# A change to a kernel

A Trainium2 kernel in raw Bass. Each change is traced through the code before it is run; then its result is given, and at the end why.

## The inputs

From the reference program:

~~~python
D_MODEL = 1024
BATCH = 1
SEQ = 256
DEPTH = 2
GRID_W = 64
HEAD_DIM = 64
QB = 128
N_BRANCH = 4
BRANCH_W = 256
A_HEADS = 4
A_KV_HEADS = 2
B_HEADS = 4
NA_ROWS = 8
NA_COLS = 16
C_HEADS = 4
C_KV_HEADS = 2
WINDOW = 128
D_HEADS = 4
MLA_Q_RANK = 192
MLA_KV_RANK = 128
MLA_NOPE = 64
MLA_ROPE = 32
MLA_V = 64
D_FF = 4 * D_MODEL
ROPE_THETA = 10000.0
EPS = 1e-6
IN_SPLITS = (
    A_HEADS * HEAD_DIM, A_KV_HEADS * HEAD_DIM, A_KV_HEADS * HEAD_DIM,
    B_HEADS * HEAD_DIM, B_HEADS * HEAD_DIM, B_HEADS * HEAD_DIM,
    C_HEADS * HEAD_DIM, C_KV_HEADS * HEAD_DIM, C_KV_HEADS * HEAD_DIM,
    MLA_Q_RANK, MLA_KV_RANK, MLA_ROPE,
)
IN_W = sum(IN_SPLITS)
kernel_name = "hybrid_gated_parallel_encoder"
_drawn_inputs = setup_inputs
def setup_inputs(seed: int = 0) -> dict:
    key = jax.random.key(seed)
    ks = jax.random.split(key, 24)
    def nrm(k, shape, scale):
        return jax.random.normal(k, shape, jnp.float32) * scale
    D = D_MODEL
    return {
        "x": nrm(ks[0], (BATCH, SEQ, D), 1.0),
        "norm1_g": 1.0 + nrm(ks[1], (DEPTH, D), 0.05),
        "w_in": nrm(ks[2], (DEPTH, D, IN_W), D ** -0.5),
        "w_gate": nrm(ks[3], (DEPTH, D, N_BRANCH * D), D ** -0.5),
        "b_gate": nrm(ks[4], (DEPTH, N_BRANCH * D), 0.1),
        "a_q_norm_g": 1.0 + nrm(ks[5], (DEPTH, HEAD_DIM), 0.05),
        "a_k_norm_g": 1.0 + nrm(ks[6], (DEPTH, HEAD_DIM), 0.05),
        "b_rel_bias": nrm(ks[7], (DEPTH, B_HEADS, 2 * NA_ROWS - 1, 2 * NA_COLS - 1), 0.5),
        "c_sink": nrm(ks[8], (DEPTH, C_HEADS), 0.5),
        "d_q_norm_g": 1.0 + nrm(ks[9], (DEPTH, MLA_Q_RANK), 0.05),
        "d_kv_norm_g": 1.0 + nrm(ks[10], (DEPTH, MLA_KV_RANK), 0.05),
        "d_w_uq": nrm(ks[11], (DEPTH, MLA_Q_RANK, D_HEADS * (MLA_NOPE + MLA_ROPE)), MLA_Q_RANK ** -0.5),
        "d_w_ukv": nrm(ks[12], (DEPTH, MLA_KV_RANK, D_HEADS * (MLA_NOPE + MLA_V)), MLA_KV_RANK ** -0.5),
        "w_branch": nrm(ks[13], (DEPTH, N_BRANCH, BRANCH_W, D), BRANCH_W ** -0.5),
        "w_o": nrm(ks[14], (DEPTH, D, D), D ** -0.5),
        "norm2_g": 1.0 + nrm(ks[15], (DEPTH, D), 0.05),
        "w_ff1": nrm(ks[16], (DEPTH, D, D_FF), D ** -0.5),
        "w_ff2": nrm(ks[17], (DEPTH, D_FF, D), D_FF ** -0.5),
        "final_g": 1.0 + nrm(ks[18], (D,), 0.05),
    }
def setup_inputs(seed=0):
    import zlib
    import numpy as np
    out = dict(_drawn_inputs(seed))
    spreads = {}
    factors = {'b_gate': 4.381,
     'a_q_norm_g': 8.0,
     'a_k_norm_g': 8.0,
     'c_sink': 8.0,
     'd_q_norm_g': 8.0,
     'd_kv_norm_g': 6.391}
    for name, (base, spread) in spreads.items():
        noise = np.random.default_rng([zlib.crc32(name.encode()), seed]).standard_normal(out[name].shape)
        drawn = base * np.exp(spread * noise) if base else spread * noise
        out[name] = __import__('jax').numpy.asarray(drawn.astype(out[name].dtype))
    for name, factor in factors.items():
        out[name] = (out[name] * factor).astype(out[name].dtype)
    return out
~~~

## The kernel

This version passes the check below. Parts that the changes do not touch are left out, as marked.

~~~python
from contextlib import ExitStack
import numpy as np
import concourse.bass as bass
from concourse import mybir
F32 = mybir.dt.float32
F32R = mybir.dt.float32r
ALU = mybir.AluOpType
ACT = mybir.ActivationFunctionType
AX = mybir.AxisListType.X
P = 128
D = 1024
SEQ = 256
T = SEQ // P
KD = D // P
DEPTH = 2
GRID_W = 64
ROWS = SEQ // GRID_W
HD = 64
H = 4
NB = 4
NA_ROWS, NA_COLS = 8, 16
BIAS_ROW = 2 * NA_COLS - 1
WINDOW = 128
QR, KVR, ROPE = 192, 128, 32
DQ = HD + ROPE
D_FF = 4 * D
EPS = 1e-6
MASKED = -1e30
AQ, AK, AV, BQ, BK, BV, CQ, CK, CV, DCQ, DCKV, DKR, IN_W = np.cumsum(
    [0, 256, 128, 128, 256, 256, 256, 256, 128, 128, QR, KVR, ROPE]).tolist()
IN_N = 8
IN_C = IN_W // IN_N
GATE_N = 4 * NB
Y_AFTER = {3 * n + 6: n for n in range(NB - 1)}
FF_N = D_FF // 256
CHUNKS = [("in", j) for j in range(IN_N)]
# ... lines 37 to 44 left out
NC = len(CHUNKS)
POS = {name: c for c, name in enumerate(CHUNKS)}
RAW, RING = 2, 4
AHEAD = 3
WMAX = KD * IN_C
assert NC % RING == 0 and NC % RAW == 0
MLP_LOOP = POS["f1", 1]
MLP_TURNS = (FF_N - 2) // 2
W_JOBS = []
# ... lines 54 to 58 left out
W_AT = {job: k for k, job in enumerate(W_JOBS)}
HEADS = [(n, hh if n % 2 else (hh % 2) * 2 + hh // 2, hh // 2, hh % 2) for n in range(NB) for hh in range(H)]
NH = len(HEADS)
STEPS = POS["y", NB - 1] + 1
SCORES, SOFTMAX, TURN, VALUES, HEAD_OUT = 7, 8, 9, 10, 11
SPLIT_AT = [[s + AHEAD] for s in range(STEPS)]
SPLIT_AT[0:2] = [[], [AHEAD, AHEAD + 1]]
X_AT = {
    "aq": (6, 0), "ak": (6, 1), "bq": (7, 1), "bk": (8, 1), "cq": (9, 1), "ck": (10, 1),
    "lq": (11, 1), "lkv": (12, 1), "uq0": (15, 0), "uq1": (15, 1), "ukv0": (16, 0), "ukv1": (16, 1),
    "dq0": (18, 1), "dk0": (19, 0), "dq1": (19, 1), "dk1": (20, 0),
}
X_JOBS = list(X_AT)
X_STEP = {at: name for name, at in X_AT.items()}
NX = len(X_JOBS)
G1, G2, BG, GQ, GKV = 0, KD, 2 * KD, 2 * KD + NB * KD, 2 * KD + NB * KD + 2
NCOL = GKV + 1
VECTORS = {G1: KD, G2: KD, BG: NB * KD, GQ: 1, GQ + 1: 1, GKV: 1}
C_ID = 0
C_RA = C_ID + P
C_RD = C_RA + 2 * T * HD
C_DIST = C_RD + 2 * T * ROPE
C_WIN = C_DIST + T * SEQ
C_FLIP = C_WIN + GRID_W
C_N = C_FLIP + P
WARM = (6, 4, 2)
DVE_LINKS, POOL_LINKS = 50, 12
def constants():
    tok = np.arange(SEQ)
    def rot(pos, half):
        inv = np.power(np.float32(10000.0), -np.arange(half, dtype=np.float32) / np.float32(half))
        ang = (pos.astype(np.float32)[:, None] * inv).astype(np.float32).astype(np.float64)
        c, s = np.cos(ang).astype(np.float32), np.sin(ang).astype(np.float32)
        return np.concatenate([c, c], 1), np.concatenate([-s, s], 1)
    rc, rs = rot(tok // GRID_W, HD // 4)
    cc, cs = rot(tok % GRID_W, HD // 4)
    dc, ds = rot(tok, ROPE // 2)
    dist = np.abs(tok[:, None] - tok[None, :]).astype(np.float32)
    dist[dist > WINDOW] = -MASKED
    col = np.arange(P) % GRID_W
    first = np.clip(col[::-1] - NA_COLS // 2, 0, GRID_W - NA_COLS)[:, None]
    kc = np.arange(GRID_W)[None, :]
    window = np.where((kc >= first) & (kc < first + NA_COLS), 0.0, MASKED).astype(np.float32)
    def tiles(a):
        return a.reshape(T, P, -1).transpose(1, 0, 2).reshape(P, -1)
    parts = [np.eye(P, dtype=np.float32), tiles(np.concatenate([rc, cc], 1)), tiles(np.concatenate([rs, cs], 1)),
             tiles(dc), tiles(ds), tiles(dist), window, np.eye(P, dtype=np.float32)[::-1] * HD ** 0.5]
    table = np.ascontiguousarray(np.concatenate(parts, 1), dtype=np.float32)
    assert table.shape == (P, C_N)
    return table
def trunk_kernel(nc, x, norm1_g, w_in, w_gate, b_gate, a_q_norm_g, a_k_norm_g, b_rel_bias, c_sink,
                 d_q_norm_g, d_kv_norm_g, d_w_uq, d_w_ukv, w_branch, w_o, norm2_g, w_ff1, w_ff2, final_g,
                 table, out):
    ctx = ExitStack()
    with ctx:
        def sb(name, shape, dt=F32):
            return ctx.enter_context(nc.sbuf_tensor(name, shape, dt))
        def ps(name, shape):
            return ctx.enter_context(nc.psum_tensor(name, shape, F32))
        def sem(name):
            return ctx.enter_context(nc.semaphore(name))
        raw = sb("raw", [P, RAW, WMAX])
        w_hi = sb("w_hi", [P, RING, WMAX], F32R)
        w_lo = sb("w_lo", [P, RING, WMAX], F32R)
        xs = sb("xs", [P, T, D])
        act_hi = sb("act_hi", [P, KD, SEQ], F32R)
        act_lo = sb("act_lo", [P, KD, SEQ], F32R)
        qkv = sb("qkv", [P, T, IN_W])
        big = sb("big", [P, 8, 512])
        h = big[:, 0:4, :].rearrange("p a b -> p (a b)").rearrange("p (t d) -> p t d", t=T)
        relu = [big[:, 4 + b, :] for b in range(2)]
        sq = [big[:, 6 + b, :] for b in range(2)]
        bias = sb("bias", [P, H, T * SEQ])
        bias_flat = bias[:, :, :].rearrange("p a b -> p (a b)")
        qd = bias_flat[:, 0:T * H * DQ].rearrange("p (t h d) -> p t h d", t=T, h=H)
        kd = bias_flat[:, T * H * DQ:2 * T * H * DQ].rearrange("p (t h d) -> p t h d", t=T, h=H)
        part_hi = sb("part_hi", [P, 2, 2, SEQ], F32R)
        part_lo = sb("part_lo", [P, 2, 2, SEQ], F32R)
        qk_ab = sb("qk_ab", [P, 8, SEQ])
        qk_c = sb("qk_c", [P, 3, SEQ])
# ... lines 139 to 170 left out
        ntop = sb("ntop", [P, 2, T])
        psum_p = sb("psum_p", [P, 2, T])
        esink = sb("esink", [P, 2, T])
        rsum = sb("rsum", [P, 2, T])
        krot = sb("krot", [P, T, ROPE])
        ident = cst[:, C_ID:C_ID + P]
        cos_a, sin_a = (cst[:, C_RA + k * T * HD:C_RA + (k + 1) * T * HD].rearrange("p (t d) -> p t d", t=T)
                        for k in range(2))
        cos_d, sin_d = (cst[:, C_RD + k * T * ROPE:C_RD + (k + 1) * T * ROPE].rearrange("p (t d) -> p t d", t=T)
                        for k in range(2))
        dist = cst[:, C_DIST:C_DIST + T * SEQ]
        flip = cst[:, C_FLIP:C_FLIP + P]
        window = cst[:, C_WIN:C_WIN + GRID_W]
        bank_w = ps("bank_w", [P, 2, 512])
        bank_acc = ps("bank_acc", [P, 4, 512])
        bank_o = ps("bank_o", [P, 512])
        bank_x = ps("bank_x", [P, 512])
        turn_banks = [bank_o[:, :], bank_x[:, :], bank_acc[:, 0, :], bank_acc[:, 1, :]]
        landed = [sem(f"landed{r}") for r in range(RAW)]
        w_hi_ready = sem("w_hi_ready")
        w_lo_ready = sem("w_lo_ready")
        w_used = sem("w_used")
        x_landed = [sem(f"x_landed{t}") for t in range(T)]
        ident_landed = sem("ident_landed")
        cst_landed = sem("cst_landed")
        rows_landed = sem("rows_landed")
        d_rows_landed = sem("d_rows_landed")
        rows_clear = sem("rows_clear")
        rows_turned = sem("rows_turned")
        half_ready = sem("half_ready")
        x_ready = sem("x_ready")
        mean_ready = sem("mean_ready")
        rstd_ready = sem("rstd_ready")
        h_ready = sem("h_ready")
        h_right_ready = sem("h_right_ready")
        h_turned = sem("h_turned")
        h_hi_ready = sem("h_hi_ready")
# ... lines 208 to 239 left out
        mixed = sem("mixed")
        mix_hi_ready = sem("mix_hi_ready")
        mix_lo_ready = sem("mix_lo_ready")
        acc_done = sem("acc_done")
        relu_ready = sem("relu_ready")
        u_squared = sem("u_squared")
        u_hi_ready = sem("u_hi_ready")
        u_lo_ready = sem("u_lo_ready")
        dve_link = sem("dve_link")
        pool_link = sem("pool_link")
        final_g_landed = sem("final_g_landed")
        stored = sem("stored")
        def f32(ap):
            return ap.bitcast(F32)
        def chunk_cols(c):
            return WMAX if CHUNKS[c][0] == "in" else 2048
        def split_view(buf, c):
            return buf[:, c % RING, 0:chunk_cols(c)]
        def k_view(buf, c, k):
            return split_view(buf, c).rearrange("p (k n) -> p k n", k=k)
        def lo_count(l, c, g=0):
            return l * NC + 4 * g + (c + 1 + RAW)
        def used_count(l, c, g=0):
            return l * NC + 4 * g + (c + 1 + RING)
        block = ctx.enter_context(nc.Block())
        @block.sync
        def _(sp):
            for t in range(T):
                sp.dma_start(xs[:, t, :], x[0, t * P:(t + 1) * P, :]).then_inc(x_landed[t], 16)
            def halves(c, l, g=0):
                kind, i = CHUNKS[c]
                dst = raw[:, c % RAW, 0:chunk_cols(c)]
                if kind in ("in", "gate", "f1"):
                    w, n = {"in": (w_in, IN_C), "gate": (w_gate, 256), "f1": (w_ff1, 256)}[kind]
                    dst = dst.rearrange("p (k n) -> p k n", k=KD)
                    src = w.rearrange("l (k p) (c n) -> l c p k n", p=P, n=n)[bass.ds(l, 1), bass.ds(i + 2 * g, 1)]
                    src = src.rearrange("o a p k n -> (o a p) k n")
                    return [(dst[:, s:s + 4, :], src[:, s:s + 4, :]) for s in (0, 4)]
                dst = dst.rearrange("p (k n) -> p k n", k=2)
                if kind == "y":
                    order = "l m (k b p) n -> l m b p k n" if i % 2 else "l m (b k p) n -> l m b p k n"
                    src = w_branch.rearrange(order, b=2, k=2)[:, i][bass.ds(l, 1)]
                    src = src.rearrange("o b p k n -> (o b) p k n")
                    return [(dst[b * HD:(b + 1) * HD, :, :], src[b]) for b in range(2)]
                w = {"o": w_o, "f2": w_ff2}[kind]
                src = w.rearrange("l (c k p) n -> l c p k n", p=P, k=2)[bass.ds(l, 1), bass.ds(i + 2 * g, 1)]
                src = src.rearrange("o a p k n -> (o a p) k n")
                return [(dst[:, k, :], src[:, k, :]) for k in range(2)]
            def load(c, l, g=0):
                sp.wait_ge(w_lo_ready, l * NC + 4 * g + (c + 1))
                for dst, src in halves(c, l, g):
                    sp.dma_start(dst, src).then_inc(landed[c % RAW], 16)
            with sp.Fori(0, DEPTH) as l:
                for c in range(MLP_LOOP):
                    load(c, l)
                with sp.Fori(0, MLP_TURNS) as g:
                    for c in range(MLP_LOOP, MLP_LOOP + 4):
                        load(c, l, g)
                for c in range(MLP_LOOP + 4 * MLP_TURNS, NC):
                    load(c, l)
            for t in range(T):
                for m in range(2):
                    sp.wait_ge(h_ready, 2 * T * DEPTH + 2 * t + m + 1)
                    half = slice(m * 512, (m + 1) * 512)
                    sp.dma_start(out[0, t * P:(t + 1) * P, half], h[:, t, half]).then_inc(stored, 16)
            sp.wait_ge(stored, 16 * T * 2)
        @block.gpsimd
        def _(pool):
            link = [0]
            def chained(ins, l):
                link[0] += 1
                ins.then_inc(pool_link, 1)
                pool.wait_ge(pool_link, l * POOL_LINKS + (link[0]))
# ... lines 313 to 323 left out
            pool.dma_start(cst[:, C_ID + P:], table[:, C_ID + P:]).then_inc(cst_landed, 16)
            def inverse_root(dst, src, inv_width, l):
                n = src.shape[-1]
                chained(nc.gpsimd.tensor_tensor(src, src, inv_width, ALU.mult), l)
                chained(nc.gpsimd.tensor_tensor(src, src, eps[:, 0:n], ALU.add), l)
                return nc.gpsimd.tensor_tensor(dst, src, neg_half[:, 0:n], ALU.pow)
            def norm(k, l):
                for t in range(T):
                    left, right = (mean[:, t, m:m + 1] for m in range(2))
                    pool.wait_ge(mean_ready, 2 * (k * T) + (2 * t + 1))
                    chained(nc.gpsimd.tensor_tensor(left, left, eps[:, 0:1], ALU.add), l)
                    pool.wait_ge(mean_ready, 2 * (k * T) + (2 * t + 2))
                    chained(nc.gpsimd.tensor_tensor(left, left, right, ALU.add), l)
                    nc.gpsimd.tensor_tensor(rstd[:, t:t + 1], left, neg_half[:, 0:1], ALU.pow).then_inc(rstd_ready, 1)
            with pool.Fori(0, DEPTH) as l:
                norm(2 * l, l)
                pool.dma_start(gain_qk[:, 0, :], a_q_norm_g[bass.ds(l, 1), :].to_broadcast([P, HD])).then_inc(gains_landed, 16)
                pool.dma_start(gain_qk[:, 1, :], a_k_norm_g[bass.ds(l, 1), :].to_broadcast([P, HD])).then_inc(gains_landed, 16)
                pool.dma_start(sink[:, :], c_sink[bass.ds(l, 1), :].to_broadcast([P, H])).then_inc(sink_landed, 16)
                uq = d_w_uq[bass.ds(l, 1)].rearrange("o k n -> (o k) n")
                pool.dma_start(w_uq[:, 0, :], uq[0:P, :]).then_inc(lat_landed, 16)
                pool.dma_start(w_uq[0:QR - P, 1, :], uq[P:QR, :]).then_inc(lat_landed, 16)
                pool.dma_start(w_ukv[:, :], d_w_ukv[bass.ds(l, 1)].rearrange("o k n -> (o k) n")).then_inc(lat_landed, 16)
                pool.wait_ge(sink_landed, l * 16 + 16)
                nc.gpsimd.tensor_tensor(nsink[:, :], sink[:, :], neg_one[:, :], ALU.mult).then_inc(nsink_ready, 1)
# ... lines 349 to 351 left out
                for hd in range(H):
                    for t in range(T):
                        for r in range(2):
                            row = 2 * t + 1 - r
                            at = (NA_ROWS - 1 - row) * BIAS_ROW + NA_COLS - 1 - (GRID_W - 1)
                            table_h = b_rel_bias[bass.ds(l, 1), hd]
                            src = bass.AP(tensor=table_h.tensor, offset=table_h.offset + at,
                                          ap=[[1, GRID_W], [BIAS_ROW, ROWS], [1, GRID_W]])
                            dst = bias[r * GRID_W:(r + 1) * GRID_W, hd, t * SEQ:(t + 1) * SEQ].rearrange(
                                "p (r c) -> p r c", c=GRID_W)
                            pool.dma_start(dst, src).then_inc(bias_landed, 16)
                pool.wait_ge(cst_landed, 16)
                pool.wait_ge(bias_landed, l * (16 * H * T * 2) + 16 * H * T * 2)
# ... lines 365 to 374 left out
                    nc.gpsimd.tensor_tensor(mix[:, k % 4, :], mix[:, k % 4, :], tmp[:, k % 2, :], ALU.add).then_inc(mixed, 1)
                norm(2 * l + 1, l)
                used = link[0]
            assert used == POOL_LINKS, used
            pool.dma_start(scratch[:, 0:D], final_g.rearrange("(o d) -> o d", o=1).to_broadcast([P, D])).then_inc(final_g_landed, 16)
            link[0] = 0
            norm(2 * DEPTH, DEPTH)
        @block.scalar
        def _(act):
            act.dma_start(ident, table[:, C_ID:C_ID + P]).then_inc(ident_landed, 16)
            act.wait_ge(rows_clear, 1)
            for v, at, n in ((norm1_g, G1, KD), (norm2_g, G2, KD), (b_gate, BG, NB * KD)):
                rows = vec_rows[DEPTH * at:DEPTH * (at + n), :]
                act.dma_start(rows, v.rearrange("l (k p) -> (l k) p", p=P)).then_inc(rows_landed, 16)
            nc.scalar.activation(warm[:, :], warm[:, :], ACT.Exp)
            def split_hi(c, l, g=0):
                if c >= NC:
                    return
                act.wait_ge(landed[c % RAW], l * (NC // RAW * 32) + g * 64 + (c // RAW + 1) * 32)
                act.wait_ge(w_used, l * NC + 4 * g + (c + 1))
                nc.scalar.activation(split_view(w_hi, c), raw[:, c % RAW, 0:chunk_cols(c)],
                                     ACT.Copy).then_inc(w_hi_ready, 1)
            def square_sum(k, parts):
                for t, m in parts:
                    act.wait_ge(x_ready, 2 * (k * T) + (2 * t + m + 1))
                    half = slice(m * 512, (m + 1) * 512)
                    nc.scalar.activation(h[:, t, half], xs[:, t, half], ACT.Square, scale=float(D) ** -0.5,
                                         accum_out=mean[:, t, m:m + 1]).then_inc(mean_ready, 1)
            def scale_right(k, t):
                act.wait_ge(rstd_ready, k * T + (t + 1))
                nc.scalar.activation(h[:, t, 512:D], xs[:, t, 512:D], ACT.Copy,
                                     scale=rstd[:, t:t + 1]).then_inc(h_right_ready, 1)
            def turned_hi(k, gain):
                for kc in range(KD):
                    act.wait_ge(h_turned, k * 4 + (kc // 2 + 1))
                    src = turn_banks[kc // 2][:, (kc % 2) * SEQ:(kc % 2 + 1) * SEQ]
                    nc.scalar.activation(act_hi[:, kc, :], src, ACT.Copy,
                                         scale=vec[:, gain + kc:gain + kc + 1]).then_inc(h_hi_ready, 1)
            def evac(step, l):
                name = X_STEP.get(step)
                if name is None:
                    return
                act.wait_ge(x_turned, l * NX + (X_JOBS.index(name) + 1))
                x2 = bank_x[:, :].rearrange("p (b s) -> p b s", b=2)
                if name in ("aq", "bq", "cq"):
                    ins = nc.scalar.activation(qT["abc".index(name[0])], x2, ACT.Copy)
                elif name == "bk":
                    ins = nc.scalar.activation(kT[1], x2, ACT.Copy)
                elif name in ("ak", "ck"):
                    ins = nc.scalar.activation(kT["abc".index(name[0])][:, 0, :], x2[:, 0, :], ACT.Copy)
                elif name == "lq":
                    nc.scalar.activation(latT[:, 0, :], x2[:, 0, :], ACT.Copy, scale=vec[:, GQ:GQ + 1])
                    ins = nc.scalar.activation(latT[0:QR - P, 1, :], x2[0:QR - P, 1, :], ACT.Copy,
                                               scale=vec[0:QR - P, GQ + 1:GQ + 2])
                elif name == "lkv":
                    ins = nc.scalar.activation(latT[:, 2, :], x2[:, 0, :], ACT.Copy, scale=vec[:, GKV:GKV + 1])
                elif name in ("uq0", "uq1"):
                    t = int(name[-1])
                    ins = nc.scalar.activation(qd[:, t, :, :].rearrange("p h d -> p (h d)"), bank_x[:, 0:H * DQ], ACT.Copy)
# ... lines 434 to 443 left out
            def exps(i, l):
                n, hd, _, _ = HEADS[i]
                b = i % 2
                act.wait_ge(top_ready, l * NH + (i + 1))
                if i >= 2:
                    act.wait_ge(prob_turned, l * NH + (i - 1))
                if n == 2:
                    act.wait_ge(sink_landed, l * 16 + 16)
                    nc.scalar.activation(esink[:, b, :], ntop[:, b, :], ACT.Exp, bias=sink[:, hd:hd + 1])
                scale = (DQ if n == 3 else HD) ** -0.5
# ... lines 454 to 457 left out
            def probT_evac(i, l):
                b = i % 2
                act.wait_ge(prob_turned, l * NH + (i + 1))
                if i >= 2:
                    act.wait_ge(pv_done, l * NH + (i - 1))
                nc.scalar.activation(probT[:, b, :, :].rearrange("p t s -> p (t s)"), bank_acc[:, 2 + b, :],
                                     ACT.Copy).then_inc(probT_ready, 1)
            def heads_hi(i, l):
                n, _, blk, half = HEADS[i]
                if half == 0:
                    return
                act.wait_ge(pv_done, l * NH + (i + 1))
                if n >= 2:
                    act.wait_ge(w_used, used_count(l, POS["y", n - 2]))
                nc.scalar.activation(part_hi[:, n % 2, blk, :], bank_o[:, blk * SEQ:(blk + 1) * SEQ],
                                     ACT.Copy).then_inc(o_hi_ready, 1)
            def gate(i, l):
                act.wait_ge(w_used, used_count(l, POS["gate", i]))
                if i >= 8:
                    act.wait_ge(y_read, l * 16 + (i - 7))
                bank = bank_w[:, W_AT["gate", i, 0] % 2, :]
                for d in range(2):
                    ins = nc.scalar.activation(big[:, i % 8, d * SEQ:(d + 1) * SEQ], bank[:, d * SEQ:(d + 1) * SEQ],
                                               ACT.Tanh, bias=vec[:, BG + 2 * i + d:BG + 2 * i + d + 1], scale=0.5)
                ins.then_inc(gate_tanh, 1)
            def mlp(i, l, g=0):
                b = i % 2
                act.wait_ge(w_used, used_count(l, POS["f1", i], g))
                nc.scalar.activation(relu[b], bank_w[:, b, :], ACT.Relu).then_inc(relu_ready, 1)
                act.wait_ge(relu_ready, l * FF_N + 2 * g + (i + 1))
                nc.scalar.activation(part_hi[:, b, :, :].rearrange("p k s -> p (k s)"), relu[b],
                                     ACT.Square).then_inc(u_hi_ready, 1)
            with act.Fori(0, DEPTH) as l:
# ... lines 491 to 498 left out
                for s in range(STEPS):
# ... lines 500 to 507 left out
                    if kind == "in":
                        act.wait_ge(in_half, l * IN_N + (j + 1))
                        nc.scalar.activation(qkv[:, 0, j * IN_C:(j + 1) * IN_C], bank_w[:, 0, 0:IN_C],
                                             ACT.Copy).then_inc(in_act, 1)
                    for c in SPLIT_AT[s]:
                        split_hi(c, l)
                    if kind == "gate":
                        gate(j, l)
                    evac((s, 1), l)
                for q in range(4):
                    act.wait_ge(mixed, l * 12 + (8 + q + 1))
                    nc.scalar.activation(act_hi[:, 2 * q:2 * q + 2, :].rearrange("p k s -> p (k s)"), mix[:, q, :],
                                         ACT.Copy, scale=0.5).then_inc(mix_hi_ready, 1)
                split_hi(POS["o", 3], l)
                split_hi(POS["f1", 0], l)
# ... lines 523 to 527 left out
                turned_hi(2 * l + 1, G2)
                split_hi(POS["f2", 0], l)
                mlp(0, l)
                with act.Fori(0, MLP_TURNS) as g:
                    for i in (1, 2):
                        split_hi(POS["f1", i] + AHEAD - 1, l, g)
                        mlp(i, l, g)
                        split_hi(POS["f2", i - 1] + AHEAD - 1, l, g)
                split_hi(POS["f2", FF_N - 1], l)
                mlp(FF_N - 1, l)
            square_sum(2 * DEPTH, ((0, 0), (0, 1), (1, 0), (1, 1)))
        @block.vector
        def _(dve):
            link = [0]
            def chained(ins, l):
                link[0] += 1
                ins.then_inc(dve_link, 1)
                dve.wait_ge(dve_link, l * DVE_LINKS + link[0])
            nc.vector.memset(warm[:, :], 0.0)
            nc.vector.memset(vec_rows[:, :], 0.0).then_inc(rows_clear, 1)
            dve.sem_inc(w_lo_ready, RAW)
            for t in range(T):
                dve.wait_ge(x_landed[t], 16)
                dve.sem_inc(x_ready, 2)
            dve.wait_ge(rows_turned, 1)
            for at, n in VECTORS.items():
                src = bank_x[:, DEPTH * at:DEPTH * (at + n)].rearrange("p (l c) -> p l c", l=DEPTH)
                dst = vec_all[:, :].rearrange("p (l c) -> p l c", l=DEPTH)[:, :, at:at + n]
                ins = nc.vector.tensor_scalar(dst, src, 0.5 if at == BG else 1.0, None, ALU.mult)
            ins.then_inc(rows_clear, 1)
            dve.wait_ge(rows_clear, 2)
            def split_lo(c, l, g=0):
                if c >= NC:
                    return
                dve.wait_ge(w_hi_ready, l * NC + 4 * g + (c + 1))
                nc.vector.tensor_tensor(split_view(w_lo, c), raw[:, c % RAW, 0:chunk_cols(c)], f32(split_view(w_hi, c)),
                                        ALU.subtract).then_inc(w_lo_ready, 1)
            def scale_left(k, t):
                dve.wait_ge(rstd_ready, k * T + (t + 1))
                nc.vector.tensor_scalar(h[:, t, 0:512], xs[:, t, 0:512], rstd[:, t:t + 1], None, ALU.mult).then_inc(h_ready, 1)
            def turned_lo(k, gain):
                for kc in range(KD):
                    dve.wait_ge(h_hi_ready, k * KD + (kc // 2 * 2 + 2))
                    src = turn_banks[kc // 2][:, (kc % 2) * SEQ:(kc % 2 + 1) * SEQ]
                    nc.vector.scalar_tensor_tensor(out=act_lo[:, kc, :], in0=src, scalar=vec[:, gain + kc:gain + kc + 1],
                                                   in1=f32(act_hi[:, kc, :]), op0=ALU.mult,
                                                   op1=ALU.subtract).then_inc(h_lo_ready, 1)
            def residual(k, last_chunk, l, parts=((0, 0), (0, 1), (1, 0), (1, 1))):
                for t, m in parts:
                    if (t, m) == (1, 1):
                        dve.wait_ge(w_used, used_count(l, POS[last_chunk]))
                    else:
                        dve.wait_ge(acc_done, l * 6 + (3 * k + 2 * t + m + 1))
                    xv = xs[:, t, m * 512:(m + 1) * 512]
                    nc.vector.tensor_tensor(xv, xv, bank_acc[:, 2 * t + m, :], ALU.add).then_inc(x_ready, 1)
            qk_a = scratch[:, 0:T * 384].rearrange("p (t c) -> p t c", t=T)
            rot_a = scratch[:, T * 384:2 * T * 384].rearrange("p (t c) -> p t c", t=T)
            def a_squares(l):
                dve.wait_ge(in_act, l * IN_N + 2)
                dve.wait_ge(in_dve, l * IN_N + 2)
                chained(nc.vector.tensor_tensor(qk_a, qkv[:, :, AQ:AV], qkv[:, :, AQ:AV], ALU.mult), l)
                nc.vector.tensor_reduce(ss_a[:, :, :].rearrange("p t h -> p (t h)"),
                                        qk_a.rearrange("p t (h d) -> p (t h) d", d=HD), AX, ALU.add).then_inc(ss_a_ready, 1)
            def a_norm(l):
# ... lines 592 to 594 left out
                for t in range(T):
                    src, dst = (v[:, t, :].rearrange("p (h d) -> p h d", d=HD) for v in (qkv[:, :, AQ:AV], qk_a))
                    for a, b, step, to in ((0, 4, 2, 0), (1, 4, 2, 2), (4, 6, 1, 4)):
                        scale = rs_a[:, t, a:b:step]
                        ins = nc.vector.tensor_tensor(dst[:, to:to + 2, :], src[:, a:b:step, :],
                                                      scale.unsqueeze(2).to_broadcast([P, 2, HD]), ALU.mult)
                chained(ins, l)
# ... lines 602 to 625 left out
            def c_order(l):
                dve.wait_ge(in_act, l * IN_N + IN_N)
                dve.wait_ge(in_dve, l * IN_N + IN_N)
                for t in range(T):
                    ins = nc.vector.tensor_copy(cq_order[:, t].rearrange("p (g u d) -> p g u d", g=2, u=2),
                                                qkv[:, t, CQ:CK].rearrange("p (u g d) -> p g u d", u=2, g=2))
                ins.then_inc(cq_ready, 1)
            def d_squares(l):
                dve.wait_ge(in_act, l * IN_N + IN_N)
                dve.wait_ge(a_ready, l + 1)
                dve.wait_ge(in_dve, l * IN_N + IN_N)
                chained(nc.vector.tensor_tensor(sq_d, qkv[:, :, DCQ:DKR], qkv[:, :, DCQ:DKR], ALU.mult), l)
                nc.vector.tensor_reduce(ss_d[:, :, 0], sq_d[:, :, 0:QR], AX, ALU.add)
                nc.vector.tensor_reduce(ss_d[:, :, 1], sq_d[:, :, QR:QR + KVR], AX, ALU.add).then_inc(ss_d_ready, 1)
            def d_norm(l):
                dve.wait_ge(rs_d_ready, l + 1)
                for t in range(T):
                    for k, (a, b) in enumerate(((DCQ, DCKV), (DCKV, DKR))):
                        v = qkv[:, t, a:b]
                        ins = nc.vector.tensor_scalar(v, v, rs_d[:, t, k:k + 1], None, ALU.mult)
                ins.then_inc(lat_ready, 1)
# ... lines 647 to 684 left out
            def normalise(i, l):
                n, _, _, _ = HEADS[i]
                b = i % 2
                dve.wait_ge(exp_ready, l * NH + (i + 1))
                if n == 2:
                    chained(nc.vector.tensor_tensor(psum_p[:, b, :], psum_p[:, b, :], esink[:, b, :], ALU.add), l)
                chained(nc.vector.reciprocal(rsum[:, b, :], psum_p[:, b, :]), l)
                for t in range(T):
                    ins = nc.vector.tensor_scalar(prob[:, b, t, :], prob[:, b, t, :], rsum[:, b, t:t + 1], None, ALU.mult)
                ins.then_inc(prob_ready, 1)
            def heads_lo(i, l):
                n, _, blk, half = HEADS[i]
                if half == 0:
                    return
                dve.wait_ge(o_hi_ready, l * (NH // 2) + (i // 2 + 1))
                nc.vector.tensor_tensor(part_lo[:, n % 2, blk, :], bank_o[:, blk * SEQ:(blk + 1) * SEQ],
                                        f32(part_hi[:, n % 2, blk, :]), ALU.subtract).then_inc(o_lo_ready, 1)
            def mix_lo(q, l):
                dve.wait_ge(mix_hi_ready, l * 4 + (q + 1))
                v = [a[:, 2 * q:2 * q + 2, :].rearrange("p k s -> p (k s)") for a in (act_hi, act_lo)]
                nc.vector.scalar_tensor_tensor(out=v[1], in0=mix[:, q, :], scalar=0.5, in1=f32(v[0]), op0=ALU.mult,
                                               op1=ALU.subtract).then_inc(mix_lo_ready, 1)
            def branch(n, l, quarters):
                dve.wait_ge(gate_tanh, l * GATE_N + (4 * n + 4))
                for q in quarters:
                    if q < 3:
                        dve.wait_ge(y_done, l * 12 + (3 * n + q + 1))
                    else:
                        dve.wait_ge(w_used, used_count(l, POS["y", n]))
                    y = bank_w[:, W_AT["y", n, q] % 2, :]
# ... lines 715 to 720 left out
                    if k >= 2:
                        dve.wait_ge(mixed, l * 12 + (k - 1))
                    nc.vector.scalar_tensor_tensor(out=tmp[:, k % 2, :], in0=g, scalar=1.0, in1=y, op0=ALU.add,
                                                   op1=ALU.mult).then_inc(y_read, 1)
                    if n == NB - 1 and q:
                        mix_lo(q - 1, l)
            def mlp(i, l, g=0):
                b = i % 2
                dve.wait_ge(relu_ready, l * FF_N + 2 * g + (i + 1))
                nc.vector.tensor_tensor(sq[b], relu[b], relu[b], ALU.mult).then_inc(u_squared, 1)
                dve.wait_ge(u_squared, l * FF_N + 2 * g + (i + 1))
                dve.wait_ge(u_hi_ready, l * FF_N + 2 * g + (i + 1))
                nc.vector.tensor_tensor(part_lo[:, b, :, :].rearrange("p k s -> p (k s)"), sq[b],
                                        f32(part_hi[:, b, :, :].rearrange("p k s -> p (k s)")),
                                        ALU.subtract).then_inc(u_lo_ready, 1)
            with dve.Fori(0, DEPTH) as l:
                chained(nc.vector.tensor_copy(vec[:, :], vec_all[:, bass.ds(l * NCOL, NCOL)]), l)
                scale_left(2 * l, 0)
                scale_left(2 * l, 1)
                split_lo(0, l)
                turned_lo(2 * l, G1)
                split_lo(1, l)
                split_lo(2, l)
                for s in range(STEPS):
                    kind, j = CHUNKS[s]
                    if s == 2:
                        a_squares(l)
                    if 0 <= s - SOFTMAX < NH:
                        maxima(s - SOFTMAX, l)
                    if 0 <= s - HEAD_OUT < NH:
                        heads_lo(s - HEAD_OUT, l)
                    if kind == "y":
                        branch(j, l, (0, 1))
                    if kind == "in":
                        dve.wait_ge(w_used, used_count(l, j))
                        nc.vector.tensor_copy(qkv[:, 1, j * IN_C:(j + 1) * IN_C], bank_w[:, 1, 0:IN_C]).then_inc(in_dve, 1)
                    if s == 3:
                        a_norm(l)
                    if s == 4:
                        a_rotate(l)
                    if kind != "y":
                        for c in SPLIT_AT[s]:
                            split_lo(c, l)
                    if 0 <= s - SOFTMAX < NH:
                        normalise(s - SOFTMAX, l)
                    if kind == "y":
                        branch(j, l, (2, 3))
                        for c in SPLIT_AT[s]:
                            split_lo(c, l)
                    if s == 8:
                        c_order(l)
# ... lines 772 to 806 left out
        def _(pe):
            pe.sem_inc(w_used, RING)
            pe.wait_ge(ident_landed, 16)
            def keep_warm(n):
                for _ in range(n):
                    nc.tensor.matmul(bank_w[:, 1, 0:P], ident, ident, start=True, stop=True)
# ... lines 813 to 815 left out
            nc.tensor.transpose(bank_x[:, 0:DEPTH * NCOL], vec_rows[:, :],
                                ident[0:DEPTH * NCOL, 0:DEPTH * NCOL]).then_inc(rows_turned, 1)
            def split_product(dst, sides, start, stop, ready=None):
                for k, (s_hi, s_lo, m_hi, m_lo) in enumerate(sides):
                    if ready is not None:
                        pe.wait_ge(h_lo_ready, ready + (k + 1))
                    first, last = start and k == 0, stop and k == len(sides) - 1
                    nc.tensor.matmul(dst, s_hi, m_hi, start=first, stop=False)
                    nc.tensor.matmul(dst, s_hi, m_lo, start=False, stop=False)
                    ins = nc.tensor.matmul(dst, s_lo, m_hi, start=False, stop=last)
                return ins
            def turn_h(k):
                for t in range(T):
                    keep_warm(WARM[t])
                    pe.wait_ge(h_ready, k * T + (t + 1))
                    for kc in range(KD):
                        if kc == KD // 2:
                            pe.wait_ge(h_right_ready, k * T + (t + 1))
                        at = (kc % 2) * SEQ + t * P
                        ins = nc.tensor.transpose(turn_banks[kc // 2][:, at:at + P], h[:, t, kc * P:(kc + 1) * P], ident)
                        if t == T - 1 and kc % 2 == 1:
                            ins.then_inc(h_turned, 1)
# ... lines 838 to 908 left out
            def turn_prob(i, l):
                b = i % 2
                pe.wait_ge(prob_ready, l * NH + (i + 1))
                if i >= 2:
                    pe.wait_ge(probT_ready, l * NH + (i - 1))
                for kt in range(T):
                    for t in range(T):
                        at = kt * SEQ + t * P
                        ins = nc.tensor.transpose(bank_acc[:, 2 + b, at:at + P], prob[:, b, t, kt * P:(kt + 1) * P], ident)
                ins.then_inc(prob_turned, 1)
# ... lines 919 to 932 left out
            def project(j, l):
                pe.wait_ge(w_lo_ready, lo_count(l, j))
                hi, lo = k_view(w_hi, j, KD), k_view(w_lo, j, KD)
                for t in range(T):
                    if j:
                        pe.wait_ge((in_act, in_dve)[t], l * IN_N + j)
                    tok = slice(t * P, (t + 1) * P)
                    sides = [(act_hi[:, kc, tok], act_lo[:, kc, tok], hi[:, kc, :], lo[:, kc, :]) for kc in range(KD)]
                    ins = split_product(bank_w[:, t, 0:IN_C], sides, True, True, 2 * l * KD if j == 0 and t == 0 else None)
                    ins.then_inc(w_used if t == T - 1 else in_half, 1)
            def bank_free(job, l):
                k = W_AT[job]
                if k < 2:
                    pe.wait_ge((in_act, in_dve)[k], l * IN_N + IN_N)
                    return
                kind, n, q = W_JOBS[k - 2]
                if kind == "gate":
                    pe.wait_ge(gate_tanh, l * GATE_N + (n + 1))
                else:
                    pe.wait_ge(y_read, l * 16 + (4 * n + q + 1))
            def feature_blocks(bank, c, ready=None):
                hi, lo = k_view(w_hi, c, KD), k_view(w_lo, c, KD)
                for d in range(2):
                    sides = [(hi[:, kc, d * P:(d + 1) * P], lo[:, kc, d * P:(d + 1) * P], act_hi[:, kc, :], act_lo[:, kc, :])
                             for kc in range(KD)]
                    ins = split_product(bank[:, d * SEQ:(d + 1) * SEQ], sides, True, True, ready if d == 0 else None)
                ins.then_inc(w_used, 1)
            def gate(i, l):
                bank_free(("gate", i, 0), l)
                pe.wait_ge(w_lo_ready, lo_count(l, POS["gate", i]))
                feature_blocks(bank_w[:, W_AT["gate", i, 0] % 2, :], POS["gate", i])
            def branch(n, l):
                c = POS["y", n]
                pe.wait_ge(w_lo_ready, lo_count(l, c))
                pe.wait_ge(o_lo_ready, l * (NH // 2) + (2 * n + 2))
                hi, lo = k_view(w_hi, c, 2), k_view(w_lo, c, 2)
                for q in range(4):
                    bank_free(("y", n, q), l)
                    for d in range(2):
                        f = slice((2 * q + d) * P, (2 * q + d + 1) * P)
                        sides = [(hi[:, k, f], lo[:, k, f], part_hi[:, n % 2, k, :], part_lo[:, n % 2, k, :]) for k in range(2)]
                        ins = split_product(bank_w[:, W_AT["y", n, q] % 2, d * SEQ:(d + 1) * SEQ], sides, True, True)
                    ins.then_inc(y_done if q < 3 else w_used, 1)
            def token_sum(c, a_hi, a_lo, t, m, start, stop):
                hi, lo = k_view(w_hi, c, 2), k_view(w_lo, c, 2)
                tok, half = slice(t * P, (t + 1) * P), slice(m * 512, (m + 1) * 512)
                sides = [(a_hi[:, k, tok], a_lo[:, k, tok], hi[:, k, half], lo[:, k, half]) for k in range(2)]
                return split_product(bank_acc[:, 2 * t + m, :], sides, start, stop)
            def mlp_in(i, l, g=0):
                c = POS["f1", i]
                if i >= 2:
                    pe.wait_ge(relu_ready, l * FF_N + 2 * g + (i - 1))
                pe.wait_ge(w_lo_ready, lo_count(l, c, g))
                feature_blocks(bank_w[:, i % 2, :], c, (2 * l + 1) * KD if i == 0 else None)
            def mlp_out(i, l, g=0):
                c = POS["f2", i]
                pe.wait_ge(w_lo_ready, lo_count(l, c, g))
                pe.wait_ge(u_lo_ready, l * FF_N + 2 * g + (i + 1))
                for t in range(T):
                    for m in range(2):
                        ins = token_sum(c, part_hi[:, i % 2], part_lo[:, i % 2], t, m, i == 0, False)
                ins.then_inc(w_used, 1)
            def mlp_out_last(l):
                a, b = FF_N - 2, FF_N - 1
                for i, t, m in ((a, 0, 0), (a, 0, 1), (b, 0, 0), (b, 0, 1), (a, 1, 0), (b, 1, 0), (a, 1, 1), (b, 1, 1)):
                    c = POS["f2", i]
                    if (t, m) == (0, 0):
                        pe.wait_ge(w_lo_ready, lo_count(l, c))
                        pe.wait_ge(u_lo_ready, l * FF_N + (i + 1))
                    ins = token_sum(c, part_hi[:, i % 2], part_lo[:, i % 2], t, m, False, i == b)
                    if (t, m) == (1, 1):
                        ins.then_inc(w_used, 1)
                    elif i == b:
                        ins.then_inc(acc_done, 1)
            with pe.Fori(0, DEPTH) as l:
# ... lines 1008 to 1026 left out
                def w_o_sum(c, t, m):
                    if (t, m) == (0, 0):
                        pe.wait_ge(mix_lo_ready, l * 4 + (c + 1))
                        pe.wait_ge(w_lo_ready, lo_count(l, POS["o", c]))
                    ins = token_sum(POS["o", c], act_hi[:, 2 * c:2 * c + 2], act_lo[:, 2 * c:2 * c + 2], t, m,
                                    c == 0, c == 3)
                    if (t, m) == parts[-1]:
                        ins.then_inc(w_used, 1)
                    elif c == 3:
                        ins.then_inc(acc_done, 1)
# ... lines 1037 to 1056 left out
_INS = ["x", "norm1_g", "w_in", "w_gate", "b_gate", "a_q_norm_g", "a_k_norm_g", "b_rel_bias", "c_sink", "d_q_norm_g",
        "d_kv_norm_g", "d_w_uq", "d_w_ukv", "w_branch", "w_o", "norm2_g", "w_ff1", "w_ff2", "final_g"]
def kernel(**inputs):
    import concourse.bacc as bacc
    from concourse.bass_utils import run_bass_kernel_spmd
    nc = bacc.Bacc("TRN2", target_bir_lowering=False, num_devices=1)
    arrays = {f"in_{n}": np.ascontiguousarray(inputs[n]) for n in _INS}
    arrays["in_table"] = constants()
    args = [nc.dram_tensor(n, a.shape, mybir.dt.from_np(a.dtype), kind="ExternalInput").ap() for n, a in arrays.items()]
    args.append(nc.dram_tensor("out_y", (1, SEQ, D), F32, kind="ExternalOutput").ap())
    trunk_kernel(nc, *args)
    r = run_bass_kernel_spmd(nc, [arrays], core_ids=[0])
    return r.results[0]["out_y"]
~~~

## The check

Each version is built for the chip and then run in the instruction-level simulator with its race detector on. The run must end, and the outputs must be finite and agree with the reference within bounds. A version can fail by a data race, a semaphore race, a deadlock, NaN or inf, wrong values, a read of memory that it has not written, or a refusal by the build. The simulator fills memory that was never written with NaN and refuses most reads of bytes that still belong to an earlier tile.

## Change 1, to the kernel above

~~~diff
--- before.py
+++ after.py
@@ -81,7 +81,7 @@
 C_WIN = C_DIST + T * SEQ
 C_FLIP = C_WIN + GRID_W
 C_N = C_FLIP + P
-WARM = (6, 4, 2)
+WARM = (4, 3, 2)
 DVE_LINKS, POOL_LINKS = 50, 12
 def constants():
     tok = np.arange(SEQ)
@@ -186,7 +186,7 @@
         bank_o = ps("bank_o", [P, 512])
         bank_x = ps("bank_x", [P, 512])
         turn_banks = [bank_o[:, :], bank_x[:, :], bank_acc[:, 0, :], bank_acc[:, 1, :]]
-        landed = [sem(f"landed{r}") for r in range(RAW)]
+        landed = [[sem(f"landed{r}_{h}") for h in range(2)] for r in range(RAW)]
         w_hi_ready = sem("w_hi_ready")
         w_lo_ready = sem("w_lo_ready")
         w_used = sem("w_used")
@@ -255,10 +255,20 @@
             return WMAX if CHUNKS[c][0] == "in" else 2048
         def split_view(buf, c):
             return buf[:, c % RING, 0:chunk_cols(c)]
+        def loads_of_half(c):
+            return 2 if CHUNKS[c][0] == "y" and CHUNKS[c][1] % 2 == 0 else 1
         def k_view(buf, c, k):
             return split_view(buf, c).rearrange("p (k n) -> p k n", k=k)
+        def half_view(buf, slot, c, h):
+            n = chunk_cols(c) // 2
+            return buf[:, slot, h * n:(h + 1) * n]
+        def landed_count(l, c, h, g=0):
+            here = [16 * loads_of_half(b) for b in range(c % RAW, NC, RAW)]
+            return l * sum(here) + 16 * (4 // RAW) * g + sum(here[:c // RAW + 1])
+        def hi_count(l, c, h, g=0):
+            return l * (2 * NC) + 8 * g + (2 * c + h + 1)
         def lo_count(l, c, g=0):
-            return l * NC + 4 * g + (c + 1 + RAW)
+            return l * (2 * NC) + 8 * g + (2 * c + 2 + 2 * RAW)
         def used_count(l, c, g=0):
             return l * NC + 4 * g + (c + 1 + RING)
         block = ctx.enter_context(nc.Block())
@@ -266,29 +276,31 @@
         def _(sp):
             for t in range(T):
                 sp.dma_start(xs[:, t, :], x[0, t * P:(t + 1) * P, :]).then_inc(x_landed[t], 16)
-            def halves(c, l, g=0):
+            def load_half(c, h, l, g=0):
+                sp.wait_ge(w_lo_ready, l * (2 * NC) + 8 * g + (2 * c + h + 1))
                 kind, i = CHUNKS[c]
-                dst = raw[:, c % RAW, 0:chunk_cols(c)]
+                done = landed[c % RAW][h]
+                dst = half_view(raw, c % RAW, c, h)
                 if kind in ("in", "gate", "f1"):
                     w, n = {"in": (w_in, IN_C), "gate": (w_gate, 256), "f1": (w_ff1, 256)}[kind]
-                    dst = dst.rearrange("p (k n) -> p k n", k=KD)
                     src = w.rearrange("l (k p) (c n) -> l c p k n", p=P, n=n)[bass.ds(l, 1), bass.ds(i + 2 * g, 1)]
-                    src = src.rearrange("o a p k n -> (o a p) k n")
-                    return [(dst[:, s:s + 4, :], src[:, s:s + 4, :]) for s in (0, 4)]
-                dst = dst.rearrange("p (k n) -> p k n", k=2)
-                if kind == "y":
-                    order = "l m (k b p) n -> l m b p k n" if i % 2 else "l m (b k p) n -> l m b p k n"
-                    src = w_branch.rearrange(order, b=2, k=2)[:, i][bass.ds(l, 1)]
-                    src = src.rearrange("o b p k n -> (o b) p k n")
-                    return [(dst[b * HD:(b + 1) * HD, :, :], src[b]) for b in range(2)]
-                w = {"o": w_o, "f2": w_ff2}[kind]
-                src = w.rearrange("l (c k p) n -> l c p k n", p=P, k=2)[bass.ds(l, 1), bass.ds(i + 2 * g, 1)]
-                src = src.rearrange("o a p k n -> (o a p) k n")
-                return [(dst[:, k, :], src[:, k, :]) for k in range(2)]
+                    src = src.rearrange("o a p k n -> (o a p) k n")[:, h * KD // 2:(h + 1) * KD // 2, :]
+                    sp.dma_start(dst.rearrange("p (k n) -> p k n", k=KD // 2), src).then_inc(done, 16)
+                elif kind == "y":
+                    if i % 2:
+                        src = w_branch.rearrange("l m (k p) n -> l m k p n", p=P)[:, i, h][bass.ds(l, 1)]
+                        sp.dma_start(dst, src.rearrange("o p n -> (o p) n")).then_inc(done, 16)
+                    else:
+                        for b in range(2):
+                            src = w_branch.rearrange("l m (b k p) n -> l m b k p n", b=2, k=2)[:, i, b, h][bass.ds(l, 1)]
+                            sp.dma_start(dst[b * HD:(b + 1) * HD, :], src.rearrange("o p n -> (o p) n")).then_inc(done, 16)
+                else:
+                    w = {"o": w_o, "f2": w_ff2}[kind]
+                    src = w.rearrange("l (c k p) n -> l c k p n", p=P, k=2)[:, :, h][bass.ds(l, 1), bass.ds(i + 2 * g, 1)]
+                    sp.dma_start(dst, src.rearrange("o a p n -> (o a p) n")).then_inc(done, 16)
             def load(c, l, g=0):
-                sp.wait_ge(w_lo_ready, l * NC + 4 * g + (c + 1))
-                for dst, src in halves(c, l, g):
-                    sp.dma_start(dst, src).then_inc(landed[c % RAW], 16)
+                for h in range(2):
+                    load_half(c, h, l, g)
             with sp.Fori(0, DEPTH) as l:
                 for c in range(MLP_LOOP):
                     load(c, l)
@@ -390,10 +402,11 @@
             def split_hi(c, l, g=0):
                 if c >= NC:
                     return
-                act.wait_ge(landed[c % RAW], l * (NC // RAW * 32) + g * 64 + (c // RAW + 1) * 32)
                 act.wait_ge(w_used, l * NC + 4 * g + (c + 1))
-                nc.scalar.activation(split_view(w_hi, c), raw[:, c % RAW, 0:chunk_cols(c)],
-                                     ACT.Copy).then_inc(w_hi_ready, 1)
+                for h in range(2):
+                    act.wait_ge(landed[c % RAW][h], landed_count(l, c, h, g))
+                    nc.scalar.activation(half_view(w_hi, c % RING, c, h), half_view(raw, c % RAW, c, h),
+                                         ACT.Copy).then_inc(w_hi_ready, 1)
             def square_sum(k, parts):
                 for t, m in parts:
                     act.wait_ge(x_ready, 2 * (k * T) + (2 * t + m + 1))
@@ -545,7 +558,7 @@
                 dve.wait_ge(dve_link, l * DVE_LINKS + link[0])
             nc.vector.memset(warm[:, :], 0.0)
             nc.vector.memset(vec_rows[:, :], 0.0).then_inc(rows_clear, 1)
-            dve.sem_inc(w_lo_ready, RAW)
+            dve.sem_inc(w_lo_ready, 2 * RAW)
             for t in range(T):
                 dve.wait_ge(x_landed[t], 16)
                 dve.sem_inc(x_ready, 2)
@@ -559,9 +572,10 @@
             def split_lo(c, l, g=0):
                 if c >= NC:
                     return
-                dve.wait_ge(w_hi_ready, l * NC + 4 * g + (c + 1))
-                nc.vector.tensor_tensor(split_view(w_lo, c), raw[:, c % RAW, 0:chunk_cols(c)], f32(split_view(w_hi, c)),
-                                        ALU.subtract).then_inc(w_lo_ready, 1)
+                for h in range(2):
+                    dve.wait_ge(w_hi_ready, hi_count(l, c, h, g))
+                    nc.vector.tensor_tensor(half_view(w_lo, c % RING, c, h), half_view(raw, c % RAW, c, h),
+                                            f32(half_view(w_hi, c % RING, c, h)), ALU.subtract).then_inc(w_lo_ready, 1)
             def scale_left(k, t):
                 dve.wait_ge(rstd_ready, k * T + (t + 1))
                 nc.vector.tensor_scalar(h[:, t, 0:512], xs[:, t, 0:512], rstd[:, t:t + 1], None, ALU.mult).then_inc(h_ready, 1)
@@ -736,8 +750,8 @@
             with dve.Fori(0, DEPTH) as l:
                 chained(nc.vector.tensor_copy(vec[:, :], vec_all[:, bass.ds(l * NCOL, NCOL)]), l)
                 scale_left(2 * l, 0)
+                split_lo(0, l)
                 scale_left(2 * l, 1)
-                split_lo(0, l)
                 turned_lo(2 * l, G1)
                 split_lo(1, l)
                 split_lo(2, l)
~~~

### Trace

1. Hunks in order.
 - `WARM` becomes (4, 3, 2): fewer warm-up matmuls into `bank_w[:, 1, 0:P]`.
 - `landed` becomes two semaphores per raw slot, one per half.
 - New helpers: `loads_of_half`, `half_view`, `landed_count`, `hi_count`. `lo_count` now counts halves.
 - `load_half` replaces `halves`: a wait on `w_lo_ready` per half, then one or two DMAs into half of `raw`.
 - `split_hi` issues two activations per chunk; the `w_used` wait comes first, then a `landed` wait per half.
 - `w_lo_ready` is seeded with `2 * RAW` = 4.
 - `split_lo` issues two subtractions per chunk.
 - `split_lo(0, l)` moves ahead of `scale_left(2 * l, 1)`.

2. `WARM`: turn_h indexes `WARM[t]` for t = 0, 1, so 4 and 3 exist. The matmuls only shrink in number and carry no increments in the printed lines. No wait depends on their count there.

3. Semaphore counts. Is `w_lo_ready` consistent? Its seed is 4 and each half adds 1. After chunk c of layer l the value is l·2NC + 4 + 2c + 2, which is `lo_count` with `2 * c + 2 + 2 * RAW`. A loop turn covers 4 chunks, hence 8 increments, matching `8 * g`. `hi_count` has no seed: after half h of chunk c it is 2c + h + 1. For c = 0 these are 1 and 2; for c = 1, 3 and 4. PE waits for both halves through `lo_count`, so it never reads a half that is not split.

4. `landed_count`. For r = 0, chunks 0, 2, 4 give 16, 32, 48 on each half's semaphore. An even `y` chunk has two DMAs per half, and `loads_of_half` gives 2, hence 32. A loop turn puts two f1/f2 chunks on each slot, adding 32 per half; `16 * (4 // RAW) * g` = 32g. After the loop `sum(here[:c // RAW + 1])` already contains the loop chunks. The layer total is `sum(here)`. Could a later DMA on that semaphore satisfy an earlier wait? The next load of half h of the slot waits for the old half h to be split, and that split follows the `landed` wait. That question closes with the load's own wait.

5. Source views. `in`: IN_W = 2144, IN_C = 268, WMAX = 8·268 = 2144; half is 1072 = 4·268, exactly k 0..3 or 4..7. `gate`/`f1`: half is 1024 = 4·256. `o`/`f2`: `[:, :, h]` selects k = h, 1024 columns. Odd `y`: `(k p)` with p = 128 gives row k·128 + partition, the same rows as `(k b p)` with partition b·64 + p. Even `y`: row b·128 + h·64 + p goes to partition b·64 + p, as the removed pattern did. Shapes agree: [128, 1024], or [64, 1024] twice.

6. Reuse of `raw` inside a layer. load_half(c, h) waits for l·2NC + 8g + 2c + h + 1. Take c = 2, l = 0: half 0 waits for 5, which is seed 4 plus chunk 0 half 0; half 1 waits for 6, chunk 0 half 1. So half h is released by half h of the chunk two earlier. This is sound when the new half lies inside old halves 0..h.
 - Same sizes: [0,1072) over [0,1072), and [0,1024) over [0,1024). Closed.
 - `in` followed by a 2048-column chunk (c = 8 over c = 6): new half 0 [0,1024) lies inside old half 0 [0,1072). New half 1 [1024,2048) touches both old halves, and DVE increments for half 1 only after half 0. Closed.

7. What about a 2048-column chunk followed by an `in` chunk? That occurs when layer 1 begins. `CHUNKS` starts with the eight `in` chunks, `NC % RAW == 0`, and the layer ends in MLP chunks, whose `chunk_cols` is 2048. So chunk 0 of layer 1 takes slot 0 from chunk NC-2 of layer 0.
 - Old half 1 of that chunk: `buf[:, slot, h * n:(h + 1) * n]` with n = 1024, columns [1024, 2048).
 - New half 0: n = 1072, columns [0, 1072).
 - They share columns 1024..1071, 48 words per partition.
 - The new load waits for 1·2NC + 0 + 0 + 1 = 2NC + 1.
 - Increments after layer 0's chunk NC-2 half 0: 4 + 2(NC-2) + 1 = 2NC + 1.
 So the DMA for layer 1 chunk 0 half 0 is released by half 0 alone of the old chunk. Old half 1 needs 2NC + 2.

8. Is there another order between that DMA and old half 1's readers? The readers are `split_hi`'s second activation (ACT, `half_view(raw, ...)` with h = 1) and `split_lo`'s second subtraction (DVE). SP's previous wait is chunk NC-1 half 1: 2(NC-1) + 2 = 2NC, which is chunk NC-3 half 1, earlier still. The `Fori` counts are cumulative with `l * (2 * NC)`, and no printed line makes SP wait on ACT or DVE at its back edge. The old half 1 DMA itself also need not have landed: nothing SP waited for covers `landed[0][1]`, and the Trainium skill says two DMAs through the same engine are not ordered in their writes; only the completion semaphore orders them. So the new DMA's write of columns 1024..1071 is unordered with the old DMA's write and with the ACT and DVE reads.
 The same holds for chunk 1 of layer 1 in slot 1: it waits for 2NC + 3, which is chunk NC-1 half 0. In the removed code a load waited for the whole old chunk's single increment, so unequal halves did not matter.

9. Do `w_hi` and `w_lo` have the same overlap? `split_hi` still waits `w_used` for the whole chunk four earlier before either half, and `split_lo` follows through `w_hi_ready`. PE's read of old bytes is complete then. No race there.

10. Moved `split_lo(0, l)`. It waits for ACT's split of chunk 0, whose printed preconditions are `w_used` and `landed`. PE's turn_h waits for `h_ready` k·T + 2 from `scale_left(·, 1)`, now behind the split. ACT's order at the layer start is left out (lines 491 to 498); the printed waits of the chunk 0 split need earlier chunks only, so no cycle appears. `h_ready` stays in order on DVE.

11. Operands: ACT and DVE on SBUF fp32 views at 4-byte multiples; 1072 and 1024 words are aligned. Two extra semaphores, no extra SBUF.

12. Weighing: the counts and views hold; the fault is step 7. It is present in the synchronisation of every run, since DEPTH = 2 always crosses from 2048-column chunks to `in`. Damage to values depends on timing, but the missing order does not. The forecast is a data race on `raw`, slot 0, columns 1024..1071, at the start of layer 1.

Verdict before the run: it fails with a data race (chance of passing: 5 in 100).

### Result

The version failed with a data race.

~~~text
RaceCondition: Single-core race (core 0)
WRITE(raw) without proper synchronization with prior op READ(raw) which is DVE instruction #350, but this WRITE is only synchronized with DVE instructions through #349. The current op is SDMA packets on HWDGE queue of SP (qSPDynamicHW) engines 0,1,2,3,4,5,6,7,8,9,10,11,12,13,14,15 (#134 on engine 0).
Prior Instruction I-2883 : DVE TensorTensor wait:S[w_hi_ready]>=R[DVE_tmp_2880] out=[dt.float32r@w_lo_set+5312:[[8576, 128], [1, 1024]]] in=[dt.float32@raw_set+1024:[[4288, 128], [1, 1024]], dt.float32@w_hi_set+5312:[[8576, 128], [1, 1024]]] op=AluOpType.subtract  update:S[w_lo_ready]++1
Current Instruction I-68 :  SP DMACopy out=[dt.float32@raw_set:[[4288, 128], [268, 4], [1, 268]], R64[SP_bcreg0_lo:SP_bcreg0_hi]] in=[dt.float32@in_w_in_set:R[SP_tmp_66][[2144, 128], [274432, 4], [1, 268]], R64[SP_bcreg0_lo:SP_bcreg0_hi]] queue=qSPDynamicHW mode=Copy oob_is_err=True cce_op=AluOpType.bypass single_packet=False ant_dge_precooked=True  update:S[landed0_0]+=16
~~~

## Trying a fix

Steps 7 and 8 found it: SP's I-68 writes `raw` half 0 synchronised through DVE #349, while #350 (I-2883) reads 1024 words from column 1024. A repair must separate the halves. Fixing half 1 of `raw` at 1072 covers both slots and keeps each half's own release.

~~~diff
--- before.py
+++ after.py
@@ -262,5 +262,6 @@
         def half_view(buf, slot, c, h):
             n = chunk_cols(c) // 2
-            return buf[:, slot, h * n:(h + 1) * n]
+            at = h * (WMAX // 2 if buf is raw else n)
+            return buf[:, slot, at:at + n]
         def landed_count(l, c, h, g=0):
             here = [16 * loads_of_half(b) for b in range(c % RAW, NC, RAW)]
~~~

In `raw`, half 0 now stays within columns 0 to 1071 and half 1 starts at 1072, ending at 2096 or 2144, so it fits in `WMAX`. Release by the same old half then suffices at every size change. `w_hi` and `w_lo` stay contiguous for `k_view`, protected by `w_used`. No count changes. The remaining risk is a second fault later in layer 1, such as a semaphore race, that the stop hid; the traced counts make it small. Chance of passing: 94 in 100.

The patched version passed the check.

The run confirms that half 1 of `raw` at a fixed 1072 removes the race, and no second fault showed; the patched version was not run on a chip. This cures the fault: no wait or count changed, and each half keeps its own release. It gives up nothing of the change; 2048-column chunks merely leave 48 columns between their halves. Separating the halves is not the only repair, as the text before the run had it: the wait in `load_half` could instead ask for the whole old chunk when `c < RAW`.

## Why change 1 failed

The deciding rule comes from the code: a load of half h is released by half h of the chunk before it in the slot, so the new half h must not touch a half of that chunk after h. Lying inside halves 0 to h, the test of step 6, is enough but not needed: in the patched version the new half 0 of 1072 columns is longer than the old one of 1024 and touches no other half. Before the change, one increment per whole chunk protected the slot.

A chip can be harmed: nothing holds the DMA back from 48 words per partition that ACT and DVE may still need, and the Trainium skill's page on DMA leaves ordering to the completion semaphore. Damage on a chip was not run.

The trace in hindsight. The forecast was right. Step 7 decided it, with the overlap and the target count, and step 8 closed the other possible orders. The message confirms step 7's assumption that a 2048-column chunk precedes layer 1's chunk 0, which leaned partly on the left-out end of `CHUNKS`. Step 10 rested on left-out ACT lines; the patched version keeps the moved `split_lo(0, l)` and the counts of steps 3 and 4, so those doubts close in the simulator. The slot 1 race of step 8 and the unordered old DMA write are not named by the message; the fixed halves of the patched version remove both.

To carry over. When a buffer's release is split into per-half counts, check that the new half h touches no old half that its count has not released, for every size of chunk that shares the slot, including at the turn from one layer to the next, where a smaller chunk is followed by a larger one.
